# A change to a kernel

A Trainium2 kernel in Tile. Each change is traced through the code before it is run; then its result is given, and at the end why.

## The inputs

From the reference program:

~~~python
D_MODEL = 1024
BATCH = 1
SEQ = 512
DEPTH = 2
CHUNK = 64
RMS_EPS = 1e-6
DN_WIDTH = D_MODEL // 2
DN_DHEAD = 128
DN_HEADS = DN_WIDTH // DN_DHEAD
DN_CONV = 4
SA_WIDTH = D_MODEL // 4
SA_DHEAD = 64
SA_HEADS = SA_WIDTH // SA_DHEAD
SA_DKV = SA_DHEAD
IDX_HEADS = 4
IDX_DHEAD = 64
IDX_TOPK_MAX = 256
Q_BLOCK = 128
HG_WIDTH = D_MODEL // 4
HG_DHEAD = 64
HG_HEADS = HG_WIDTH // HG_DHEAD
D_MIX = DN_WIDTH + SA_WIDTH + HG_WIDTH
D_FF = 2816
FFN_CONV = 3
SPLIT_SIZES = (DN_WIDTH, DN_WIDTH, DN_WIDTH, DN_WIDTH, DN_HEADS, DN_HEADS,
               SA_WIDTH, SA_DKV, SA_DKV, IDX_HEADS * IDX_DHEAD, IDX_DHEAD, IDX_HEADS,
               HG_WIDTH, HG_WIDTH, HG_WIDTH, HG_WIDTH)
D_IN = sum(SPLIT_SIZES)
SPLIT_POINTS = tuple(int(p) for p in np.cumsum(SPLIT_SIZES)[:-1])
HEAD_DIM = 64
LRU_WIDTH = D_MODEL // 2
LRU_BLOCKS = LRU_WIDTH // HEAD_DIM
SB_HEADS = D_MODEL // 256
FOX_HEADS = D_MODEL // 256
SB_WIDTH = SB_HEADS * HEAD_DIM
CONV_WIDTH = 4
LRU_C = 8.0
def setup_inputs(seed=0):
    out = dict(first_inputs(seed))
    for name, value in second_inputs(seed + 1).items():
        if name != "x":
            out[name + "_2"] = value
    return out
def setup_inputs(seed=0):
    import zlib
    import numpy as np
    out = dict(_drawn_inputs(seed))
    spreads = {}
    factors = {'hg_lb': 7.337,
     'hg_norm': 2.996,
     'b_fgate_2': 34.216,
     'conv_b_2': 2.889,
     'b_rgate_2': 57.214,
     'b_igate_2': 32.888,
     'g_qk_2': 3.513}
    for name, (base, spread) in spreads.items():
        noise = np.random.default_rng([zlib.crc32(name.encode()), seed]).standard_normal(out[name].shape)
        drawn = base * np.exp(spread * noise) if base else spread * noise
        out[name] = __import__('jax').numpy.asarray(drawn.astype(out[name].dtype))
    for name, factor in factors.items():
        out[name] = (out[name] * factor).astype(out[name].dtype)
    return out
~~~

## The kernel

This version passes the check below. Parts that the changes do not touch are left out, as marked.

~~~python
from contextlib import ExitStack, contextmanager
import numpy as np
import concourse.bass as bass
import concourse.tile as tile
from concourse import mybir
F32 = mybir.dt.float32
F32R = mybir.dt.float32r
I32 = mybir.dt.int32
AF = mybir.ActivationFunctionType
ALU = mybir.AluOpType
AX = mybir.AxisListType
PSUM = bass.MemoryType.PSUM
MUL, ADD, SUB, MAX, MIN = ALU.mult, ALU.add, ALU.subtract, ALU.max, ALU.min
# ... lines 14 to 16 left out
NEG = -1.0e30
EPS = 1.0e-6
WBLK = 8
ALL = slice(0, 512)
HALVES = (slice(0, 256), slice(256, 512))
# ... lines 22 to 37 left out
TOKC = 332
NT2 = 16
FX0 = 12
TOKC2 = 516
def constants():
    p = np.arange(128)[:, None]
    ph = p % 64
# ... lines 45 to 57 stand in the diff
    c2.append(np.concatenate([one(np.broadcast_to(p == h, (128, 128))) for h in range(4)], 1))
    return np.eye(128, dtype=np.float32), np.concatenate(c1, 1), np.concatenate(c2, 1)
_ID, _K1, _K2 = constants()
WPRI = 100000
TOPC, HGC = 2.4, 0.34
FXC, SBC = 2.97, 0.28
CLK2 = {"F": 7.0, "S": 32.0, "U": 93.0}
# ... lines 65 to 73 left out
M1B = dict(mm=2, dn=3, sc=1, cx=2)
SCB = ("sc", "sc")
DOB = "sc"
TOPO = (1, 2, 3)
ATB = ("dn", "dn", "cx")
HFF = ([(f"g{d}", 1) for d in range(8)], [(f"g{d}", 1, 1) for d in range(8, 12)])
CLK = {"A": 10.94, "B": 55.01, "C": 60.87, "G": 117.0, "D": 49.46}
def build(tc, a, out, layers=(0, 1), blocks=(1, 2), parts=None, dbg=None):
    nc = tc.nc
    V, A, PE, G = nc.vector, nc.scalar, nc.tensor, nc.gpsimd
    es = ExitStack()
    ent = es.enter_context
    pers = ent(tc.tile_pool(name="pers", bufs=1))
    wp = ent(tc.tile_pool(name="wp", bufs=2))
# ... lines 88 to 91 left out
    psum = ent(tc.tile_pool(name="psum", bufs=1, space=PSUM, reuse_waits="tile"))
    drp = ent(tc.tile_pool(name="drp", bufs=1, space=bass.MemoryType.DRAM))
    def tt(o, x, y, op):
        return V.tensor_tensor(o, x, y, op=op)
    def ts(o, x, s1, op0, s2=None, op1=None):
        if op1 is None:
            return V.tensor_scalar(o, x, s1, None, op0=op0)
        return V.tensor_scalar(o, x, s1, s2, op0=op0, op1=op1)
    def stt(o, x, s, y, op0, op1):
        return V.scalar_tensor_tensor(o, x, s, y, op0=op0, op1=op1)
    def act(o, x, f, **kw):
        return A.activation(o, x, f, **kw)
    def mm(o, l, r, start=True, stop=True, **kw):
        return PE.matmul(o, l, r, start=start, stop=stop, **kw)
    def bc(x, n):
        return x.unsqueeze(len(x.shape)).to_broadcast([*x.shape, n])
    def dump(name, ap):
        if dbg is not None and name in dbg:
# ... lines 110 to 119 left out
        return psum.tile([128, 512], F32, tag=f"b{b}", name=name)
    def pst(tag="cx", name="ps"):
        turn = state["banks"][tag]
        turn.append(turn.pop(0))
        return bank(turn[-1], name)
# ... lines 125 to 135 left out
    ident = pers.tile([128, 128], F32, name="ident")
    ones = pers.tile([128, 1], F32, name="ones")
# ... lines 138 to 150 left out
    def c1(l, n, i=0, w=1):
# ... lines 152 to 154 left out
    def split_w(src, shape_n, tiles=None, ahead=WPRI):
        with tc.high_priority(offset=WPRI):
            st = wp.tile([128, WBLK * 128], F32, name="wst", bufs=3)
            nc.sync.dma_start(st[:, :shape_n].rearrange("p (k c) -> p k c", k=src.shape[1]), src)
        with tc.high_priority(offset=ahead):
            hi, lo = tiles or [wp.tile([128, WBLK * 128], F32R, name=n, bufs=2) for n in ("whi", "wlo")]
# ... lines 161 to 164 left out
    def lin(ps, blocks_, xs, order=None):
        n = sum(kt for _, kt, _ in blocks_)
        i = 0
        for k0, kt, src in blocks_:
            hi, lo = src if isinstance(src, tuple) else split_w(src, kt * 128)
# ... lines 170 to 177 left out
    def lin_tok(pss, src, c0, c1_, width, xs):
        n = c1_ - c0
        kb = (WBLK * 128) // n
        for k0 in range(0, KD, kb):
            kt = min(kb, KD - k0)
            hi, lo = split_w(src[:, k0:k0 + kt, c0:c1_], kt * n)
# ... lines 184 to 203 left out
        def slot(self, c=ALL):
# ... lines 205 to 212 left out
            self.q = self.pool.tile([128, 512], F32, tag=tag2, name="sq", bufs=bufs2)
# ... lines 214 to 217 left out
        def cols(self, ps, col, c=ALL):
# ... lines 219 to 230 left out
    def row_of(r, t, c=ALL):
        pr = pst(name="psr")
# ... lines 233 to 255 left out
    def make_h(nxt, d, x, row, pool, tags, c=ALL):
        hl = new_h(d)
        hi, lo, x, row = hl[0][:, c], hl[1][:, c], x[:, c], row[:, c]
# ... lines 259 to 276 left out
    def leave1(pool, l, full, tail, mgs, xs, tags, hts, nxt):
# ... lines 278 to 309 left out
        def update(i):
            c = HALVES[i]
            for d in range(KD):
                G.tensor_tensor(mgs[d][:, c], mgs[d][:, c], rbrow[:, c], op=MUL)
                tt(xs[d][:, c], xs[d][:, c], mgs[d][:, c], ADD)
                if nxt is None:
                    nc.sync.dma_start(out[:, d, c], xs[d][:, c])
                else:
                    make_h(nxt, d, xs[d], row, pool, hts[0], c)
                yield 1.0
        overlap(range(KD - nt, KD), part, take, rows, update, nxt, heads(pool, hts[1]))
        return xs, [new_h(d) for d in range(KD)], row
    class Mixed:
# ... lines 323 to 333 left out
        def finish(self, xs, nxt, hws):
# ... lines 335 to 338 left out
            def update(i):
                c = HALVES[i]
                row_of(rstd(self.yy.cols(pst(name="psn"), 0, c)), rbrow, c)
                yield 2.0
                for d in range(KD):
                    (V if d % 2 else G).tensor_tensor(mgs[i][d], mgs[i][d], rbrow[:, c], op=MUL)
                    tt(xs[d][:, c], xs[d][:, c], mgs[i][d], ADD)
                    if nxt is None:
                        nc.sync.dma_start(out[:, d, c], xs[d][:, c])
                    else:
                        make_h(nxt, d, xs[d], row, pool, (), c)
                    yield 1.0
# ... lines 351 to 369 left out
    def overlap(ds, part, take, rows, update, nxt, hws, early=False, lag=ROWC, half=0):
# ... lines 371 to 384 left out
    def heads(pool, tags):
        tiles = [None] * (4 - sum(n for _, _, n in tags) // 2)
        each = [t[:, i] for tag, bufs, n in tags
                for t in [pool.tile([128, n, WBLK * 128], F32R, tag=tag, name="hw", bufs=bufs)] for i in range(n)]
        return tiles + [each[i:i + 2] for i in range(0, len(each), 2)]
# ... lines 390 to 418 left out
    class Leave2:
# ... lines 420 to 436 left out
        def update(self, i):
            for d in range(KD if self.nxt else 0):
                make_h(self.nxt, d, self.xs[d], self.row, self.pool, self.hts[0], HALVES[i])
                yield 1.0
# ... lines 441 to 444 left out
        held = {}
# ... lines 446 to 451 left out
        held, pss = {}, {}
# ... lines 453 to 467 left out
    def ffn1(l, xs, hs, rb, nxt):
        with phase(f"f1_{l}", mm=6, cx=2) as R:
# ... lines 470 to 472 left out
            for j in range(NF):
# ... lines 474 to 476 left out
                for nt, ps in up_pair(wu, j, hs):
# ... lines 478 to 480 left out
                    act(c, u, AF.Copy, scale=c1(l, "fconv", 3 * nt + 2))
                    stt(c[:, 1:], u[:, :511], c1(l, "fconv", 3 * nt + 1), c[:, 1:], MUL, ADD)
                    stt(c[:, 2:], u[:, :510], c1(l, "fconv", 3 * nt), c[:, 2:], MUL, ADD)
                    y.append(c)
# ... lines 485 to 488 left out
                gs.append((g[:, 0], g[:, 1]))
# ... lines 490 to 495 left out
            tags = [((f"acc{i}", 1), ("sqx", 1) if i == 2 else ("sq", 2)) for i in range(3)]
            return leave1(R, l, down, (2, halves(lambda d: blocks_down(wd, d), gs, held3())), mgs, xs,
                          tags, HFF, nxt)
    def held3(pool=None):
        pairs = [[H[d + i].rearrange("p a t -> p (a t)") for i in range(2)] for d in range(0, KD, 2)]
        if pool is not None:
            pairs[:2] = heads(pool, [("hw0", 1, 2), ("hw1", 1, 2)])[2:]
        return pairs[:3], (None, None, pairs[3])
    def up_pair(w, j, hs):
        for i, nt in enumerate((j, NF + j)):
            yield nt, lin(pbig(), blocks_up(w, nt), hs) if j > 1 else state["head"][2 * j + i]
    def mix1(l, xs, hs, rb, nxt):
        with phase(f"m1_{l}", **M1B) as R:
            return mix1_in(l, xs, hs, nxt, R)
    def mix1_in(l, xs, hs, nxt, R):
        KC = R.tile([128, _K1.shape[1]], F32, name="k1c", bufs=1)
        with tc.high_priority(offset=WPRI):
# ... lines 513 to 521 stand in the diff
            return m.unsqueeze(1).to_broadcast([128, n, 64])
        if state["x"] == "sbuf":
            xd = drp.tile([128, KD, 512], F32, name=f"xd{l}")
            for d in range(KD):
                nc.sync.dma_start(xd[:, d], xs[d])
        else:
            xd = a["xT"]
        wt = a["w1t"][l]
        def proj(nt):
            return lin(pst("mm", "psl"), blocks_up(wt, nt), hs)
        N1 = R.tile([128, 4, TOKC], F32, name="n1", bufs=1)
        def tokens():
            pss = [pst(t, "pst") for t in ("mm", "mm", "cx", "dn")]
            lin_tok(pss, a["w1n"][l], 0, TOKC, TOKC, hs)
            for j in range(4):
                act(N1[:, j], pss[j][:, :TOKC], AF.Copy)
        om = [None] * 8
        def out_tile(k):
            if om[k] is None:
# ... lines 541 to 543 left out
        def dsa_index():
            qi = [R.tile([128, 512], F32, name=f"qi{t}", bufs=1) for t in range(2)]
            for q, ps in zip(qi, state["head"]):
                act(q, ps, AF.Copy)
            kk = R.tile([128, 512], F32, name="kk", bufs=1)
            act(kk, state["head"][2], AF.Copy)
            ks = R.tile([128, 512], F32, name="ks", bufs=1)
            nc.gpsimd.dma_start(ks[0:64], kk[64:128])
            nc.gpsimd.dma_start(ks[64:128], kk[0:64])
            sa.update(qi=qi, k=(kk, ks), ki=(ks, kk))
        def dsa_scores():
            wis = R.tile([128, 4, 4], F32, name="wis", bufs=1)
            ts(wis, N1[:, :, 328:332], 0.0625, MUL)
            for blk in TOPO:
                n = 128 * (blk + 1)
                w = R.tile([128, n], F32, name=f"sc{blk}", bufs=1)
                for h in range(4):
                    hf = slice(64 * (h % 2), 64 * (h % 2) + 64)
                    ps = pst()
                    mm(ps[:, :n], sa["qi"][h // 2][hf, blk * 128:blk * 128 + 128], sa["ki"][h % 2][hf, :n])
                    r = R.tile([128, 512], F32, name="dt", bufs=2)
                    act(r[:, :n], ps[:, :n], AF.Relu)
                    wi = wis[:, blk, h:h + 1]
                    if h == 0:
                        ts(w, r[:, :n], wi, MUL)
# ... lines 569 to 574 left out
        def dsa_top():
            for blk in TOPO:
# ... lines 577 to 582 left out
                ts(w, w, -2.5e38, ALU.is_gt, NEG, MUL)
                sa["b", blk] = w
        def dsa_q():
            sa["q"] = []
            for t in range(2):
                q = R.tile([128, 512], F32, tag=f"qi{t}", name=f"bq{t}", bufs=1)
                act(q, proj(BQ0 + t), AF.Copy, scale=0.125)
                sa["q"].append(q)
                yield 5.2
        def dsa_attend(t, blk):
            n = 128 * (blk + 1)
            q0 = slice(blk * 128, blk * 128 + 128)
            po = pst(ATB[2], name="pso")
            for hh in range(2):
                hf = slice(64 * hh, 64 * hh + 64)
                ps = pst(ATB[0])
                mm(ps[:, :n], sa["q"][t][hf, q0], sa["k"][hh][hf, :n])
                p = softmax(R, ps, n, sa["b", blk][:, :n])
                yield FBC * (1.6 + 0.6 * blk)
                pt = transpose_blocks(R, p, blk + 1, ATB[1])
                yield 1.0 + 0.2 * blk
                for kb in range(blk + 1):
                    mm(po[hf, :128], N1[:, kb, 256:320], pt[:, kb * 128:kb * 128 + 128], start=kb == 0,
                       stop=kb == blk)
                yield 0.2 + 0.2 * blk
            act(sa["q"][t][:, q0], po[:, :128], AF.Copy)
        dn = {}
        def dn_gates():
# ... lines 611 to 613 left out
            tt(z, N1[:, :, 324:328], c1(l, "dtb", 0, 4).unsqueeze(1).to_broadcast([128, 4, 4]), ADD)
            e = s16("de")
            act(e, z, AF.Abs)
            act(e, e, AF.Exp, scale=-1.0)
            act(e, e, AF.Ln, bias=1.0)
            stt(z, z, 0.0, e, MAX, ADD)
            ea = s16("dea")
            act(ea[:, 0], c1(l, "alog", 0, 4), AF.Exp)
            g = s16("dg")
            tt(g, z, ea[:, 0].unsqueeze(1).to_broadcast([128, 4, 4]), MUL)
            ts(g, g, -1.0, MUL)
            be = s16("dbe")
            act(be, N1[:, :, 320:324], AF.Tanh, scale=0.5)
            ts(be, be, 0.5, MUL, 0.5, ADD)
            bh = s16("dbh")
# ... lines 629 to 643 stand in the diff
            w = lambda t: c1(l, "dconv", (h * 3 + i) * 4 + t)
            y = R.tile([128, 512], F32, name="dy", bufs=2)
            act(y, ps, AF.Copy, scale=w(3))
            for t in range(3):
                s_ = 3 - t
# ... lines 649 to 735 stand in the diff
            for lv in range(1, 6):
# ... lines 737 to 805 stand in the diff
            act(sqv, src, AF.Square)
            v = sm.tile([128, 8], F32, name="v8")
            V.tensor_reduce(v[:, :n], sqv, axis=AX.X, op=ADD)
            ts(v[:, :n], v[:, :n], 1.0 / w, MUL, eps_, ADD)
            tt(O, src, bc(rsqrt(v[:, :n], n), w), MUL)
        def dn_out(p, j, O, r):
            for hh in range(2):
                act(O[:, hh], O[:, hh], AF.Copy, scale=r[:, 4 * (j % 2) + 2 * p + hh:4 * (j % 2) + 2 * p + hh + 1])
            po = pst(DOB)
            for hh in range(2):
# ... lines 816 to 824 stand in the diff
                split(out_tile(h), of32[:, hh], slice(j * 128, j * 128 + 128))
        def gate_tile(nt, dst):
            ps = proj(nt)
            y = R.tile([128, 512], F32, name="du", bufs=2)
            act(y, ps, AF.Tanh, scale=0.5)
            stt(dst, y, 1.0, ps, ADD, MUL)
        hg = {}
        def hg_in():
# ... lines 833 to 835 left out
            else:
                e = R.tile([128, 2, 2], F32, name="hle", bufs=1)
                raw = c1(l, "lb", 0, 4).rearrange("p (l t) -> p l t", t=2)
                tt(lb[:, 2:4], raw[:, 0], raw[:, 1], MAX)
                tt(e, raw, lb[:, 2:4].unsqueeze(1).to_broadcast([128, 2, 2]), SUB)
                act(e, e, AF.Exp)
                tt(lb[:, 0:2], e[:, 0], e[:, 1], ADD)
                V.reciprocal(lb[:, 0:2], lb[:, 0:2])
                tt(lb[:, 0:2], lb[:, 0:2], e[:, 1], MUL)
            ts(lb[:, 2:4], lb[:, 0:2], -1.0, MUL, 1.0, ADD)
            sc = R.tile([128, 512], F32, tag="R2", name="hsc", bufs=1)
# ... lines 847 to 854 stand in the diff
                th = R.tile([128, 512], F32, tag="du", name="th", bufs=2)
                act(th, ps, AF.Tanh, scale=0.5)
                stt(q, th, 1.0, ps, ADD, MUL)
                hg["q", t] = q
                yield 5.2
            for t in range(2):
                act(f[:, t], proj(CF0 + t), AF.Sigmoid)
                yield 5.2
            for t in range(2):
                ts(f[:, t], f[:, t], lb[:, 2 + t:3 + t], MUL, lb[:, t:t + 1], ADD)
                k = ks[:, t]
                ts(k, f[:, t], -1.0, MUL, 1.0, ADD)
# ... lines 867 to 872 left out
        def hg_intra(t):
            q, k, B = hg["q", t], hg["k", t], hg["B", t]
            At = R.tile([128, 8, 64], F32, tag="t1", name="hA", bufs=2)
            V.memset(At, 0.0)
            hg["A", t] = At
            for lv in range(6, -1, -1):
                if lv < 6:
                    h = 1 << lv
                    d = R.tile([128, 512], F32, tag="dy", name="hd", bufs=2)
                    v = lambda x: x.rearrange("p (n e c) -> p n e c", e=2, c=h)
                    Bv, dv = v(B), v(d)
                    ref = bc(Bv[:, :, 0, h - 1], h)
                    tt(dv[:, :, 0], ref, Bv[:, :, 0], SUB)
                    tt(dv[:, :, 1], Bv[:, :, 1], ref, SUB)
                    act(d, d, AF.Exp)
                    tt(dv[:, :, 0], dv[:, :, 0], v(k)[:, :, 0], MUL)
                    tt(dv[:, :, 1], dv[:, :, 1], v(q)[:, :, 1], MUL)
                    L, Rr, mask = d, d, kc[f"l{lv}"]
                else:
                    L, Rr, mask = k, q, kc["id"]
                for hh in range(2):
                    ps = pst()
                    kf = slice(64 * hh, 64 * hh + 64)
                    for n in range(8):
                        j, par = divmod(n, 2)
                        c = slice(n * 64, n * 64 + 64)
                        mm(ps[64 * par:64 * par + 64, j * 64:j * 64 + 64], L[kf, c], Rr[kf, c])
                    V.copy_predicated(At[:, 4 * hh:4 * hh + 4], rep8(mask, 4).bitcast(I32),
                                      ps[:, :256].rearrange("p (m c) -> p m c", c=64))
                yield HGC
        def hg_state(t):
# ... lines 904 to 906 left out
            d = R.tile([128, 512], F32, tag="dy", name="hd", bufs=2)
# ... lines 908 to 912 left out
            e = R.tile([128, 512], F32, tag="dy", name="hqd", bufs=2)
# ... lines 914 to 918 left out
            kdn = R.tile([128, 4, 128], F32, tag="R2", name="hkd", bufs=1)
            act(kdn.rearrange("p j k -> p (j k)"), pt, AF.Copy)
            pk = [pst(), pst()]
            for n in range(7):
                j, par = divmod(n, 2)
# ... lines 924 to 929 left out
            for n in range(1, 7):
                j, par = divmod(n, 2)
# ... lines 932 to 934 left out
        def hg_out(t, gs):
            po = pst(name="pho")
            At, Ss, e = hg["A", t], hg["S", t], hg["qd", t]
            for n in range(8):
                j, par = divmod(n, 2)
# ... lines 940 to 943 left out
            O = R.tile([128, 512], F32, tag="dy", name="hO", bufs=2)
            act(O, po, AF.Copy)
            Ov = O.rearrange("p (j h v) -> p j h v", h=2, v=64)
            for hh in range(2):
                kf = slice(64 * hh, 64 * hh + 64)
                pq = pst()
                for n in range(1, 8):
                    j, par = divmod(n, 2)
                    mm(pq[64 * par:64 * par + 64, j * 64:j * 64 + 64], e[kf, n * 64:n * 64 + 64], Ss[kf, n])
                pv = pq[:, :256].rearrange("p (j v) -> p j v", v=64)
                tt(Ov[0:64, 1:, hh], Ov[0:64, 1:, hh], pv[0:64, 1:], ADD)
                tt(Ov[64:128, :, hh], Ov[64:128, :, hh], pv[64:128], ADD)
            head_rms(O.rearrange("p (h d) -> p h d", d=64), O.rearrange("p (h d) -> p h d", d=64), 8, 64, 4 * EPS)
            pt = pst()
            for j in range(4):
                PE.transpose(pt[:, j * 128:j * 128 + 128], O[:, j * 128:j * 128 + 128], ident)
            stt(gs, pt, hg["gn"], gs, MUL, MUL)
            dump(f"oc{t}", gs)
        gn = R.tile([128, 2], F32, name="gn", bufs=1)
        ts(gn, col[1, l][:, C1["dnorm"]:C1["dnorm"] + 2], 0.5, MUL)
        dn["gn"], hg["gn"] = gn[:, 0:1], gn[:, 1:2]
        dn["z"] = False
        dn["v"] = R.tile([128, 16], F32, name="ov", bufs=1)
        zs = {}
# ... lines 968 to 973 left out
        def outputs():
            while not dn["z"]:
                yield 1.0
            for j in range(4):
                if j % 2 == 0:
                    while not {("O", 0, j + 1), ("O", 1, j + 1)} <= set(dn):
                        yield 1.0
                    v = sm.tile([128, 8], F32, name="ov")
                    ts(v, dn["v"][:, 4 * j:4 * j + 8], 1.0 / 128, MUL, EPS, ADD)
                    r = rsqrt(v, 8)
                for p in range(2):
                    dn_out(p, j, dn["O", p, j], r)
                    yield 2.0
                if j == 1:
                    done.add("delta")
        def gates():
            yield from dsa_q()
            for t in range(2):
                gs = R.tile([128, 512], F32, name="hgs", bufs=2)
                gate_tile(CG0 + t, gs)
# ... lines 994 to 1008 stand in the diff
                yield from hg_intra(t)
                yield from hg_state(t)
                hg_out(t, hg["gs", t])
                yield 5.0
            while not dn["z"]:
                yield 1.0
# ... lines 1015 to 1021 stand in the diff
            return lin((pst("mm", "psl") if state["mixer"] else pbig())[:, c], wo(d, c),
                       [(hi[:, c], lo[:, c]) for hi, lo in om])
        mixed = Mixed(R, l, mgs, part, [(("P", 1), ("dsq", 2)), (("R2", 1), ("dsq", 2)), (("t1", 2), ("dt", 2))])
        def first_half():
            while not {"delta", "sparse0", "sparse1", "hgrn"} <= done:
                yield 0.5
            yield from mixed.products(0)
# ... lines 1029 to 1031 left out
        def sparse(t):
            while len(sa.get("q", ())) < 2 or ("U", 1) not in dn:
                yield 0.5
            yield ATC * t
            for blk in range(4):
                while ("b", blk) not in sa:
                    yield 0.5
                yield from dsa_attend(t, blk)
                if blk % 2:
                    while not dn["z"]:
                        yield 1.0
                    c = HALVES[blk // 2]
                    split(out_tile(4 + t), sa["q"][t][:, c], c)
                    done.add(f"sparse{t}")
        state["mixer"] = True
        dsa_index()
        tokens()
        dn_gates()
        weave((CLK["A"], delta(0)), (CLK["B"], delta(1)), (CLK["C"], recurrence()), (CLK["G"], gates()), (CLK["D"], scores()), (0.0, sparse(0)), (0.0, sparse(1)),
              (0.0, outputs()), (0.0, first_half()))
        state["mixer"] = False
        for c in HALVES:
# ... lines 1054 to 1061 stand in the diff
        mx = sm.tile([128, 4], F32, name="mx")
        V.tensor_tensor_reduce(lg, ps[:, :n], bias, 1.0, -3.0e38, ADD, MAX, mx[:, 0:1])
        ts(mx[:, 1:2], mx[:, 0:1], -1.0, MUL)
        state["exp"] = act(lg, lg, AF.Exp, bias=mx[:, 1:2], accum_out=mx[:, 2:3])
        V.reciprocal(mx[:, 3:4], mx[:, 2:3])
        ts(lg, lg, mx[:, 3:4], MUL)
        return lg
    def transpose_blocks(R, p, nb, tag="cx"):
        pt = pst(tag)
        for kb in range(nb):
            PE.transpose(pt[:, kb * 128:kb * 128 + 128], p[:, kb * 128:kb * 128 + 128], ident)
        t = R.tile([128, 512], F32, name="pT", bufs=2)
        act(t[:, :nb * 128], pt[:, :nb * 128], AF.Copy)
        return t
    mods = {}
    def ada_row(pool):
        t = pool.tile([128, D], F32, name="crow", bufs=1)
        if "c" not in state:
            nc.sync.dma_start(t, a["c"].to_broadcast([128, D]))
# ... lines 1081 to 1086 left out
    def ada_step(l, n, row):
        if (l, "raw") not in mods:
            mods[l, "raw"] = pers.tile([128, 72], F32, name=f"mod{l}")
        st = wp.tile([128, WBLK * 128], F32, name="wst", bufs=3)
        nc.sync.dma_start(st, a["w_ada"][l, n])
        V.scalar_tensor_tensor(st, st, 1.0, row, op0=MUL, op1=MUL, accum_out=mods[l, "raw"][:, n:n + 1])
    ended = set()
    def ada_end(l, j):
        ended.add((l, j))
        m = mods[l, "raw"]
        r = slice(24 * j, 24 * j + 24)
        tt(m[:, r], m[:, r], c2(l, "bada", 24 * j, 24), ADD)
        sc, gt = m[:, 24 * j + 8:24 * j + 16], m[:, 24 * j + 16:24 * j + 24]
        stt(sc, sc, 1.0, c2(l, "gnorm", 8 * j, 8), ADD, MUL)
        f = 1.0 if j == 1 else 0.5
        ts(gt, gt, f, MUL, f, ADD)
# ... lines 1103 to 1151 left out
    def mix2_in(l, xs, hs, nxt, R):
        KC = R.tile([128, _K2.shape[1]], F32, name="k2c", bufs=1)
        with tc.high_priority(offset=WPRI):
            nc.sync.dma_start(KC, a["k2"])
        o = 0
        kc = {}
# ... lines 1158 to 1181 left out
        def attend(p, nb, hh, po, v0, q0):
            hf = slice(64 * hh, 64 * hh + 64)
# ... lines 1184 to 1189 left out
        def fox_in():
            pq = pst()
# ... lines 1192 to 1194 left out
            for i in range(4):
                ps = state["head"][i]
                tag, bufs = (("nsq", 2), ("nsq", 2), ("nacc", 1), ("pT", 2))[i]
                sq = R.tile([128, 512], F32, tag=tag, name="nsq", bufs=bufs)
# ... lines 1199 to 1207 left out
            for i in range(4):
                e = R.tile([128, 8, 64], F32, name="fe", bufs=2)
                V.tensor_copy(e, bc(r[:, 8 * i:8 * i + 8], 64))
                pr = pst()
# ... lines 1212 to 1217 left out
        def fox_gates():
# ... lines 1219 to 1231 left out
            one = R.tile([4, 512], F32, name="f1", bufs=1)
# ... lines 1233 to 1235 left out
            pn = pst()
# ... lines 1237 to 1247 left out
        def fox_attend(h):
            t, hh = divmod(h, 2)
            hf = slice(64 * hh, 64 * hh + 64)
# ... lines 1251 to 1253 left out
            po = fx["po", t]
# ... lines 1255 to 1278 left out
        def sb_attend(h, i):
            t, hh = divmod(h, 2)
            hf = slice(64 * hh, 64 * hh + 64)
            if hh == 0 and i == 0:
                sb["po", t] = pst("po", "pso")
            po = sb["po", t]
            for blk in (2 * i, 2 * i + 1):
# ... lines 1286 to 1289 left out
                be = R.tile([128, 512], F32, name="sbe", bufs=2)
# ... lines 1291 to 1294 left out
                E = R.tile([128, 512], F32, name="sbE", bufs=2)
# ... lines 1296 to 1318 left out
        def lru_in(t):
# ... lines 1320 to 1329 left out
            pr = pst("tp")
# ... lines 1331 to 1368 left out
        def stats(grp, tag, c=ALL):
            sq = [R.tile([128, 512], F32, tag=t, name="nsq", bufs=b)[:, c] for t, b in (("nacc", 1), ("nsq", 2))]
            acc = None
            for n, k in enumerate(grp):
                if n > 1:
                    sq[1] = R.tile([128, 512], F32, tag="nsq", name="nsq", bufs=2)[:, c]
# ... lines 1375 to 1456 left out
        def first_half():
            yield from wait("half")
# ... lines 1459 to 1473 left out
    def start(nxt):
        with phase("start", mm=2, cx=6) as R:
# ... lines 1476 to 1501 left out
            def update(i):
                for d in range(KD):
                    make_h(nxt, d, xs[d], row, R, [("ht", 4)], HALVES[i])
                    yield 1.0
# ... lines 1506 to 1508 left out
    st = start(parts[0])
    for p, nxt in zip(parts, list(parts[1:]) + [None]):
        st = {"m1": mix1, "f1": ffn1, "f2": ffn2, "m2": mix2}[p[0]](*p[1:], *st, nxt)
    es.close()
def pack(i):
# ... lines 1514 to 1532 left out
    t1, n1 = [], []
# ... lines 1534 to 1556 left out
    for l in range(2):
# ... lines 1558 to 1560 left out
        gn = i["g_norm_2"][l].reshape(3, 8, 128).transpose(2, 0, 1).reshape(128, 24)
# ... lines 1562 to 1590 left out
~~~

## The check

Each version is built for the chip and then run in the instruction-level simulator with its race detector on. The run must end, and the outputs must be finite and agree with the reference within bounds. A version can fail by a data race, a semaphore race, a deadlock, NaN or inf, wrong values, a read of memory that it has not written, or a refusal by the build. The simulator fills memory that was never written with NaN and refuses most reads of bytes that still belong to an earlier tile. Tile gives a tile its slot at its first write; tiles of one tag take their slots in the order in which the code first writes them, while other ready work may be reordered; a deadlock over slots is found when the kernel is built.

## Change 1, to the kernel above

~~~diff
--- before.py
+++ after.py
@@ -45,13 +45,10 @@
     f = np.arange(128)[None, :]
     f64 = np.arange(64)[None, :]
     one = lambda m: m.astype(np.float32)
-    same = (p // 64) == (f // 64)
-    c1 = [one(same), one(same & (p <= f)), one(same & (p > f)), one(ph <= f64), one(ph == f64),
-          np.where(f64 >= ph, 0.0, NEG).astype(np.float32)]
+    c1 = [one(p <= f), one(p > f), np.where(f >= p, 0.0, NEG).astype(np.float32), one(ph == f64)]
     for b in (1, 2, 4, 8, 16, 32):
         c1.append(one((ph // (2 * b) == f64 // (2 * b)) & (ph % (2 * b) < b) & (f64 % (2 * b) >= b)))
     c1.append(np.where((p < 64) & (f >= 64), NEG, 0.0).astype(np.float32))
-    c1.append(np.concatenate([one(p < 64), one(p >= 64)], 1))
     zero = np.zeros((128, 384), np.float32)
     c2 = [np.where(f > p, NEG, 0.0).astype(np.float32), one(f < p), zero, one(f >= p),
           np.concatenate([one(p < 64), one(p >= 64)], 1)]
@@ -513,9 +510,8 @@
             nc.sync.dma_start(KC, a["k1"])
         o = 0
         kc = {}
-        for n, w in (("same", 128), ("upto", 128), ("after", 128), ("tri", 64), ("id", 64), ("cbias", 64),
-                     ("l0", 64), ("l1", 64), ("l2", 64), ("l3", 64), ("l4", 64), ("l5", 64), ("first", 128),
-                     ("half", 2)):
+        for n, w in (("upto", 128), ("after", 128), ("cbias", 128), ("id", 64), ("l0", 64), ("l1", 64), ("l2", 64),
+                     ("l3", 64), ("l4", 64), ("l5", 64), ("first", 128)):
             kc[n] = KC[:, o:o + w]
             o += w
         def rep8(m, n=8):
@@ -629,15 +625,14 @@
             ts(bh, be, 0.5, MUL)
             ps = pst()
             gf = g.rearrange("p j h -> p (j h)")
-            ls = (kc["upto"], kc["after"], kc["half"][:, 0:1].to_broadcast([128, 128]),
-                  kc["half"][:, 1:2].to_broadcast([128, 128]))
+            ls = (kc["upto"], kc["after"], ones.to_broadcast([128, 128]))
             for i, m in enumerate(ls):
                 mm(ps[:, 16 * i:16 * i + 16], m, gf)
             G = s16("dG")
             V.tensor_copy(G.rearrange("p j h -> p (j h)"), ps[:, :16])
-            E = R.tile([128, 4, 4, 4], F32, name="dE", bufs=1)
-            act(E.rearrange("p a j h -> p (a j h)"), ps[:, :64], AF.Exp)
-            dn.update(g=g, be=be, bh=bh, G=G, E=E)
+            E = R.tile([128, 3, 4, 4], F32, name="dE", bufs=1)
+            act(E.rearrange("p a j h -> p (a j h)"), ps[:, :48], AF.Exp)
+            dn.update(be=be, bh=bh, G=G, E=E)
         def dn_conv(h, i, dst):
             nt = DN0 + 3 * h + i
             ps = state["head"][3] if nt == DN0 else proj(nt)
@@ -649,87 +644,87 @@
                 stt(y[:, s_:], ps[:, :512 - s_], w(t), y[:, s_:], MUL, ADD)
             u = R.tile([128, 512], F32, name="du", bufs=2)
             act(u, y, AF.Tanh, scale=0.5)
-            stt(dst, u.rearrange("p (n c) -> p n c", c=64), 1.0, y.rearrange("p (n c) -> p n c", c=64), ADD, MUL)
-        kqE = [None] * 4
-        MQ = [None] * 2
+            stt(dst, u, 1.0, y, ADD, MUL)
+        KQ, CC, MQ, UF, TB = {}, {}, {}, {}, {}
+        def blk(j):
+            return slice(j * 128, j * 128 + 128)
         def dn_head(h):
-            KQ = R.tile([128, 2, 8, 64], F32, name="KQ", bufs=2)
-            VT = R.tile([128, 8, 64], F32, tag="dsq", name="VT", bufs=2)
-            for i, dst in ((0, KQ[:, 1]), (1, KQ[:, 0]), (2, VT)):
+            p, hh = divmod(h, 2)
+            kq = KQ[h] = R.tile([128, 2, 512], F32, name=f"KQ{h}", bufs=1)
+            VT = R.tile([128, 512], F32, tag="dsq", name="VT", bufs=2)
+            for i, dst in ((0, kq[:, 1]), (1, kq[:, 0]), (2, VT)):
                 dn_conv(h, i, dst)
                 yield 5.2
-            g, be, bh, G, E = dn["g"], dn["be"], dn["bh"], dn["G"], dn["E"]
+            be, bh, G, E = dn["be"], dn["bh"], dn["G"], dn["E"]
             v8 = sm.tile([128, 8], F32, name="v8")
             for i in range(2):
                 pn = pst("dn")
                 for j in range(4):
-                    PE.transpose(pn[:, j * 128:j * 128 + 128],
-                                 KQ[:, 1 - i, 2 * j:2 * j + 2].rearrange("p n c -> p (n c)"), ident)
+                    PE.transpose(pn[:, blk(j)], kq[:, 1 - i, blk(j)], ident)
                     sq = R.tile([128, 128], F32, name="osq", bufs=2)
-                    act(sq, pn[:, j * 128:j * 128 + 128], AF.Square, accum_out=v8[:, 4 * i + j:4 * i + j + 1])
+                    act(sq, pn[:, blk(j)], AF.Square, accum_out=v8[:, 4 * i + j:4 * i + j + 1])
             ts(v8, v8, 4.0e-6, ADD)
             ri = rsqrt(v8, 8)
-            CC = R.tile([128, 6, 4], F32, name="CC", bufs=2)
+            cc = CC[h] = R.tile([128, 5, 4], F32, name=f"CC{h}", bufs=1)
             rk = ri[:, 4:8]
-            ts(CC[:, 5], ri[:, 0:4], 128.0 ** -0.5, MUL)
-            tt(CC[:, 0], CC[:, 5], E[:, 0, :, h], MUL)
-            tt(CC[:, 4], rk, be[:, :, h], MUL)
-            tt(CC[:, 1], CC[:, 4], E[:, 0, :, h], MUL)
-            tt(CC[:, 2], rk, E[:, 1, :, h], MUL)
-            V.tensor_copy(CC[:, 3], rk)
+            ts(cc[:, 4], ri[:, 0:4], 128.0 ** -0.5, MUL)
+            tt(cc[:, 0], cc[:, 4], E[:, 0, :, h], MUL)
+            tt(cc[:, 3], rk, be[:, :, h], MUL)
+            stt(cc[:, 1], cc[:, 3], -1.0, E[:, 0, :, h], MUL, MUL)
+            tt(cc[:, 2], rk, E[:, 1, :, h], MUL)
             kd = X[:, h].rearrange("p (j k) -> p j k", k=128)
             for j in range(4):
-                act(kd[:, j], pn[:, j * 128:j * 128 + 128], AF.Copy, scale=CC[:, 2, j:j + 1])
-            R1 = R.tile([128, 4, 64], F32, tag="dr", name="R1", bufs=2)
-            tt(R1, rep8(kc["tri"], 4), bc(g[:, :, h], 64), MUL)
+                act(kd[:, j], pn[:, blk(j)], AF.Copy, scale=cc[:, 2, j:j + 1])
             pg = pst("dn")
-            mm(pg[:, :256], kc["same"], R1.rearrange("p j c -> p (j c)"))
-            dS = R.tile([128, 4, 64], F32, name="dS", bufs=2)
-            tt(dS, pg[:, :256].rearrange("p (j c) -> p j c", c=64), bc(G[:, :, h], 64), SUB)
-            tt(dS, dS, rep8(kc["cbias"], 4), ADD)
+            for j in range(4):
+                PE.transpose(pg[:, blk(j)], G[:, j, h:h + 1].to_broadcast([128, 128]), ident)
+            dS = R.tile([128, 4, 128], F32, name="dS", bufs=1)
+            tt(dS, pg.rearrange("p (j c) -> p j c", c=128), bc(G[:, :, h], 128), SUB)
+            tt(dS, dS, kc["cbias"].unsqueeze(1).to_broadcast([128, 4, 128]), ADD)
             act(dS, dS, AF.Exp)
-            tt(dS, dS, bc(CC[:, 3], 64), MUL)
+            tt(dS, dS, bc(rk, 128), MUL)
             yield 2.0
-            R2 = R.tile([128, 8, 64], F32, name="R2", bufs=1)
-            tt(R2, rep8(kc["id"]), bc(CC[:, 4:6].rearrange("p a j -> p (a j)"), 64), MUL)
+            while p and ("U", 0) not in dn:
+                yield 1.0
+            pk = pst("dn")
+            for j in range(4):
+                mm(pk[:, blk(j)], kq[:, 0, blk(j)], kq[:, 0, blk(j)])
+            t1 = R.tile([128, 4, 128], F32, name="t1", bufs=2)
+            tt(t1, pk.rearrange("p (j c) -> p j c", c=128), dS, MUL)
             pr = pst("dn")
-            mm(pr, kc["same"], R2.rearrange("p j c -> p (j c)"))
-            pk = pst("dn")
-            for n in range(8):
-                j, par = divmod(n, 2)
-                mm(pk[64 * par:64 * par + 64, j * 128:j * 128 + 128], KQ[:, 0, n], KQ[:, :, n])
-            t1 = R.tile([128, 4, 2, 64], F32, name="t1", bufs=2)
-            pkv = pk.rearrange("p (j a c) -> p j a c", a=2, c=64)
-            prv = pr.rearrange("p (a j c) -> p a j c", a=2, c=64)
-            if MQ[h // 2] is None:
-                MQ[h // 2] = R.tile([128, 2, 2, 4, 64], F32, name=f"MQ{h // 2}", bufs=1)
-            for i in range(2):
-                tt(t1[:, :, i], pkv[:, :, i], dS, MUL)
-                tt(MQ[h // 2][:, i, h % 2], t1[:, :, i], prv[:, i], MUL)
+            for j in range(4):
+                PE.transpose(pr[:, blk(j)], cc[:, 3, j:j + 1].to_broadcast([128, 128]), ident)
+            prv = pr.rearrange("p (j c) -> p j c", c=128)
+            if hh == 0:
+                MQ[p] = R.tile([128, 2, 4, 128], F32, name=f"MQ{p}", bufs=1)
+                UF[p] = R.tile([128, 8, 128], F32, name=f"UF{p}", bufs=1)
+                TB[p] = R.tile([128, 2, 8, 64], F32, name="TNb", bufs=1)
+            m = slice(4 * hh, 4 * hh + 4)
+            for of in (0, 64):
+                hf = slice(of, of + 64)
+                tt(TB[p][hf, 0, m], t1[hf, :, hf], prv[hf, :, hf], MUL)
+            tt(UF[p][0:64, m, 64:128], t1[0:64, :, 64:128], prv[0:64, :, 64:128], MUL)
+            pq = pst("dn")
+            for j in range(4):
+                mm(pq[:, blk(j)], kq[:, 0, blk(j)], kq[:, 1, blk(j)])
+            tt(MQ[p][:, hh], pq.rearrange("p (j c) -> p j c", c=128), dS, MUL)
             yield 2.0
             pv = pst("dn")
             for j in range(4):
-                PE.transpose(pv[:, j * 128:j * 128 + 128], VT[:, 2 * j:2 * j + 2].rearrange("p n c -> p (n c)"), ident)
+                PE.transpose(pv[:, blk(j)], VT[:, blk(j)], ident)
             vb = X[:, 4 + h].rearrange("p (j k) -> p j k", k=128)
             for j in range(4):
-                act(vb[:, j], pv[:, j * 128:j * 128 + 128], AF.Copy, scale=bh[:, j, h:h + 1])
+                act(vb[:, j], pv[:, blk(j)], AF.Copy, scale=bh[:, j, h:h + 1])
             dn["kd", h], dn["vb", h] = kd, vb
-            kqE[h] = R.tile([128, 4, 4, 64], F32, name=f"kqE{h}", bufs=1)
-            for i in range(2):
-                pw = pst("dn")
-                for j in range(4):
-                    PE.transpose(pw[:, j * 128:j * 128 + 128], CC[:, i, j:j + 1].to_broadcast([128, 128]), ident)
-                dst = kqE[h][:, :, 1:3] if i == 0 else kqE[h][:, :, 0:4:3]
-                tt(dst, KQ[:, 1 - i].rearrange("p (j e) c -> p j e c", e=2),
-                   pw.rearrange("p (j e c) -> p j e c", e=2, c=64), MUL)
-                yield 1.0
+            yield 1.0
         def dn_inverse(p):
-            MT = MQ[p][:, 0].rearrange("p h j c -> p (h j) c")
+            MT, U = TB[p][:, 0], TB[p][:, 1]
             def flat(x):
                 return x.rearrange("p m c -> p (m c)")
-            TN = R.tile([128, 2, 8, 64], F32, name=f"TN{p}", bufs=1)
+            TN = R.tile([128, 2, 8, 64], F32, name="TNa", bufs=1)
             T, N = TN[:, 0], TN[:, 1]
-            U = R.tile([128, 8, 64], F32, name=f"U{p}", bufs=1)
+            lo, up = slice(0, 64), slice(64, 128)
+            G.memset(UF[p][up, :, lo], 0.0)
             tt(U, MT, rep8(kc["l0"]), MUL)
             stt(U, U, -1.0, rep8(kc["id"]), MUL, ADD)
             V.transpose(flat(T), flat(U))
@@ -737,69 +732,84 @@
                 tt(N, MT, rep8(kc[f"l{lv}"]), MUL)
                 ps = pst("dn")
                 for m in range(8):
-                    for hf in (slice(0, 64), slice(64, 128)):
+                    for hf in (lo, up):
                         mm(ps[hf, m * 64:m * 64 + 64], N[hf, m], T[hf, m])
                 P = R.tile([128, 8, 64], F32, name="P", bufs=1)
                 act(flat(P), ps, AF.Copy)
                 ps = pst("dn")
                 for m in range(8):
-                    for hf in (slice(0, 64), slice(64, 128)):
+                    for hf in (lo, up):
                         mm(ps[hf, m * 64:m * 64 + 64], P[hf, m], U[hf, m])
                 tt(U, U, ps.rearrange("p (m c) -> p m c", c=64), SUB)
                 if lv < 5:
                     V.transpose(flat(T), flat(U))
                 yield 4.5
-            dn["U", p] = U
+            V.transpose(flat(T)[lo], flat(U)[lo])
+            V.tensor_copy(T[32:64, :, 0:32], T[0:32, :, 32:64])
+            V.memset(T[0:32, :, 32:64], 0.0)
+            for hf in (lo, up):
+                act(UF[p][hf, :, hf], U[hf], AF.Copy)
+            ps = pst("dn")
+            for m in range(8):
+                mm(ps[up, m * 64:m * 64 + 64], UF[p][lo, m, up], T[lo, m])
+            P = R.tile([128, 8, 64], F32, name="P", bufs=1)
+            act(flat(P)[up], ps[up], AF.Copy)
+            ps = pst("dn")
+            for m in range(8):
+                mm(ps[lo, m * 64:m * 64 + 64], P[up, m], U[up, m])
+            act(UF[p][lo, :, up], ps[lo].rearrange("p (m c) -> p m c", c=64), AF.Copy, scale=-1.0)
+            yield 4.5
+            dn["U", p] = UF[p]
         def dn_scan(p):
             st = None
-            for n in range(8):
-                j, par = divmod(n, 2)
-                hf, of = slice(64 * par, 64 * par + 64), slice(64 - 64 * par, 128 - 64 * par)
-                if n == 0:
+            hs = (2 * p, 2 * p + 1)
+            for j in range(4):
+                if j == 0:
                     O = R.tile([128, 2, 128], F32, name=f"dO{p}", bufs=1)
-                elif par == 0:
+                else:
                     O = X[:, 4 + 2 * p:6 + 2 * p, (j - 1) * 128:j * 128]
-                r = R.tile([128, 2, 128], F32, tag=f"dr{p}", name="dr", bufs=1)
                 u = R.tile([128, 2, 128], F32, tag=f"dU{p}", name="dU", bufs=1)
                 pa = pst(SCB[p], "pa")
+                pu, po = ([pa[:, i + hh * 128:i + hh * 128 + 128] for hh in range(2)] for i in (0, 256))
+                r = [dn["vb", h][:, j] for h in hs]
+                if j:
+                    for i, o in ((0, pu), (1, po)):
+                        for hh, h in enumerate(hs):
+                            mm(o[hh], KQ[h][:, i, blk(j)], st[:, hh])
+                    rt = R.tile([128, 2, 128], F32, tag="dr", name="dr", bufs=1)
+                    for hh, h in enumerate(hs):
+                        stt(rt[:, hh], pu[hh], CC[h][:, 1, j:j + 1], r[hh], MUL, ADD)
+                        r[hh] = rt[:, hh]
+                    for hh, h in enumerate(hs):
+                        act(O[:, hh], po[hh], AF.Copy, scale=CC[h][:, 0, j:j + 1])
                 for hh in range(2):
-                    h = 2 * p + hh
-                    vb = dn["vb", h][hf, j]
-                    if n:
-                        mm(pa[:, hh * 128:hh * 128 + 128],
-                           kqE[h][:, j, 2 * par:2 * par + 2].rearrange("p a c -> p (a c)"), st[:, hh],
-                           start=hh == 0, stop=False, skip_group_check=True)
-                        tt(r[hf, hh], vb, pa[hf, hh * 128:hh * 128 + 128], SUB)
+                    mm(pu[hh], UF[p][:, hh * 4 + j], r[hh])
+                act(u, pa[:, :256].rearrange("p (h d) -> p h d", d=128), AF.Copy)
+                if j < 3:
+                    for hh, h in enumerate(hs):
+                        mm(pu[hh], dn["kd", h][:, j], u[:, hh])
+                for hh in range(2):
+                    mm(po[hh], MQ[p][:, hh, j], u[:, hh])
+                if j < 3:
+                    s2 = R.tile([128, 2, 128], F32, name=f"dS{p}", bufs=2)
+                    for hh, h in enumerate(hs):
+                        if j:
+                            stt(s2[:, hh], st[:, hh], dn["E"][:, 2, j, h:h + 1], pu[hh], MUL, ADD)
+                        else:
+                            V.tensor_copy(s2[:, hh], pu[hh])
+                    st = s2
+                for hh, h in enumerate(hs):
+                    w = CC[h][:, 4, j:j + 1]
+                    if j:
+                        stt(O[:, hh], po[hh], w, O[:, hh], MUL, ADD)
                     else:
-                        V.tensor_copy(r[hf, hh], vb)
+                        act(O[:, hh], po[hh], AF.Copy, scale=w)
+                yield 4.0
+                dn["O", p, j] = O
                 for hh in range(2):
-                    mm(pa[hf, hh * 128:hh * 128 + 128], dn["U", p][hf, hh * 4 + j], r[hf, hh], start=hh == 0,
-                       stop=False, skip_group_check=True)
-                act(u[hf], pa[hf, :256].rearrange("p (h d) -> p h d", d=128), AF.Copy)
-                for hh in range(2):
-                    h = 2 * p + hh
-                    mm(pa[of, hh * 128:hh * 128 + 128], MQ[p][hf, 1, hh, j], u[hf, hh], start=not n and hh == 0,
-                       stop=False, skip_group_check=True)
-                    if n < 7:
-                        mm(pa[:, 256 + hh * 128:384 + hh * 128], dn["kd", h][hf, j], u[hf, hh], start=False,
-                           stop=False, skip_group_check=True)
-                act(O[of], pa[of, :256].rearrange("p (h d) -> p h d", d=128), AF.Copy)
-                if n < 7:
-                    s2 = R.tile([128, 2, 128], F32, name=f"dS{p}", bufs=2)
-                    up = pa[:, 256:512].rearrange("p (h d) -> p h d", d=128)
-                    if n:
-                        tt(s2, st, bc(dn["E"][:, 2 + par, j, 2 * p:2 * p + 2], 128), MUL)
-                        tt(s2, s2, up, ADD)
-                    else:
-                        V.tensor_copy(s2, up)
-                    st = s2
-                yield 4.0
-                if par:
-                    dn["O", p, j] = O
-                    for hh in range(2):
-                        sq = R.tile([128, 128], F32, name="osq", bufs=2)
-                        c = 8 * (j // 2) + 4 * (j % 2) + 2 * p + hh
-                        act(sq, O[:, hh], AF.Square, accum_out=dn["v"][:, c:c + 1])
+                    sq = R.tile([128, 128], F32, name="osq", bufs=2)
+                    c = 8 * (j // 2) + 4 * (j % 2) + 2 * p + hh
+                    act(sq, O[:, hh], AF.Square, accum_out=dn["v"][:, c:c + 1])
         def head_rms(src, O, n, w, eps_=EPS):
             sq = R.tile([128, 512], F32, name="dsq", bufs=2)
             sqv = sq[:, :n * w].rearrange("p (h d) -> p h d", d=w)
@@ -816,9 +826,7 @@
                 PE.transpose(po[:, hh * 128:hh * 128 + 128], O[:, hh], ident)
             pov = po[:, :256].rearrange("p (h t) -> p h t", t=128)
             of32 = R.tile([128, 2, 128], F32, name="dof", bufs=1)
-            for hf, of in ((0, 64), (64, 0)):
-                stt(of32[:, :, of:of + 64], pov[:, :, hf:hf + 64], dn["gn"],
-                    zs[p][:, :, j * 128 + of:j * 128 + of + 64], MUL, MUL)
+            stt(of32, pov, dn["gn"], zs[p][:, :, blk(j)], MUL, MUL)
             for hh in range(2):
                 h = 2 * p + hh
                 dump(f"oa{h}{j}", of32[:, hh])
@@ -847,8 +855,8 @@
             V.memset(sc, 1.0)
             V.memset(sc[:, 0:512:64], 0.0)
             f = R.tile([128, 2, 512], F32, name="hf", bufs=1)
-            qs = R.tile([128, 2, 512], F32, tag="KQ", name="hq", bufs=2)
-            ks = R.tile([128, 2, 512], F32, tag="KQ", name="hk", bufs=2)
+            qs = R.tile([128, 2, 512], F32, tag="hqk", name="hq", bufs=2)
+            ks = R.tile([128, 2, 512], F32, tag="hqk", name="hk", bufs=2)
             for t in range(2):
                 q = qs[:, t]
                 ps = proj(CQ0 + t)
@@ -994,15 +1002,15 @@
                 hg["gs", t] = gs
                 yield 5.2
             for p in range(2):
-                while ("U", p) not in dn:
+                while ("U", 1) not in dn:
                     yield 1.0
-                zs[p] = R.tile([128, 2, 512], F32, tag=f"TN{p}", name="zs", bufs=1)
+                zs[p] = R.tile([128, 2, 512], F32, tag="TN" + "ab"[p], name="zs", bufs=1)
                 for hh in range(2):
                     gate_tile(AZ0 + 2 * p + hh, zs[p][:, hh])
                     yield 5.2
             dn["z"] = True
         def recurrence():
-            while kqE[3] is None:
+            while ("vb", 3) not in dn:
                 yield 1.0
             yield from hg_in()
             for t in range(2):
@@ -1015,7 +1023,7 @@
             for t in range(2):
                 split(out_tile(6 + t), hg["gs", t])
             done.add("hgrn")
-        mo = [R.tile([128, 4, 256], F32, tag=f"kqE{i}", name=f"mo{i}", bufs=1) for i in range(4)]
+        mo = [R.tile([128, 4, 256], F32, tag=f"KQ{i}", name=f"mo{i}", bufs=1) for i in range(4)]
         mgs = [[mo[2 * i + d // 4][:, d % 4] for d in range(KD)] for i in range(2)]
         wo = twice(a["w_out1"][l])
         def part(d, c):
@@ -1054,8 +1062,8 @@
             for d in (slice(0, 4), slice(4, 8)):
                 nc.sync.dma_start(X[:, d, c], xd[:, d, c])
         state["x"] = "sbuf"
-        hws = heads(R, [(t, b, 1) for t, b in (("MQ0", 1), ("MQ1", 1), ("KQ", 2), ("KQ", 2), ("hf", 1), ("TN0", 1),
-                                               ("TN1", 1), ("n1", 1))])
+        hws = heads(R, [(t, b, 1) for t, b in (("MQ0", 1), ("MQ1", 1), ("hqk", 2), ("hqk", 2), ("hf", 1), ("TNa", 1),
+                                               ("TNb", 1), ("n1", 1))])
         return mixed.finish([X[:, d] for d in range(KD)], nxt, hws)
     def softmax(R, ps, n, bias):
         lg = R.tile([128, 512], F32, name="dt", bufs=2)[:, :n]
~~~

### Trace

1. The hunks in order.
 - `constants`: `same`, `tri`, `half` go; `upto` and `after` lose the `same` mask; `cbias` becomes 128-wide.
 - `mix1_in` table: 11 names instead of 14.
 - `dn_gates`: `E` becomes [128,3,4,4]; the third sum uses `ones`; `g` is no longer stored.
 - `dn_conv`: flat 512-column `dst`.
 - `dn_head`: tags `KQ0..3`, `CC0..3`, `dS` (1 buf), `MQ{p}`, `UF{p}`, `TNb`; "dn" banks; a new wait on `("U", 0)`.
 - `dn_inverse`: tag `TNa`, U inside `TB`, plus a block step that extends 64 to 128.
 - `dn_scan`: 4 trips, one "sc" bank each, tag `dr`.
 - `dn_out`: one `stt`.
 - `hg_in`, `gates`, `recurrence`, `mo`, `hws`: tags `hqk`, `TNa/TNb`, `KQ{i}`, and changed waits.

2. Constants. Producer widths are 128,128,128,64,6×64,128 = 960. The consumer reads upto, after, cbias (128 each), id 64, l0..l5, first 128 = 960, in the same order. `KC` takes its width from `_K1.shape[1]`. Every printed use of `kc["same"]`, `kc["tri"]` and `kc["half"]` is removed by the diff. Closed.

3. Gates. `mm(ps[:, 16 * i:16 * i + 16], m, gf)` computes m.T @ g: `p <= f` gives the inclusive sum over 128 tokens, `p > f` the suffix, and ones the total. `ones` is a [128,1] persistent tile; its fill is in a left-out line. Three blocks give 48 columns, and `ps[:, :48]` is what Exp reads. `dn["g"]` has no remaining printed reader.

4. Does `G` in `dn_inverse` mean the decay tile? `G.memset(UF[p][up, :, lo], 0.0)` stands in a function that does not bind G. `dn_gates` and `dn_head` bind their own locals only, so this G is `nc.gpsimd`. Its target is SBUF, legal for that engine. Likewise `blk` is a local or a parameter in the dsa and sparse code, so `blk(j)` in `dn_head`, `dn_scan` and `dn_out` reaches the function.

5. `dn_head` arithmetic. The transpose of `G[:, j, h:h+1].to_broadcast([128, 128])` gives G[c] on every row. Minus G[p] plus `cbias` this is non-positive for c>=p and about -1e30 below, so Exp is finite or 0. `ri[:, 0:4]` is q (i=0 transposes `kq[:, 1]`), and `ri[:, 4:8]` is k. The last `pn` is k, which is what `kd` scales. `cc` rows 0..4 are all written. `rk` lives in a small tile, but its last read `bc(rk, 128)` comes before the first following yield. Each `tt` has at most one PSUM input (`pk`, `prv`, `pq` or `pg`), as the Trainium skill's PSUM page requires.

6. Is all of `UF` written before the scan reads it? Quadrants (row, column): lo/up by the `tt` on `UF[p][0:64, m, 64:128]` for m=0:4 and 4:8; up/lo by the memset; lo/lo and up/up by `act(UF[p][hf, :, hf], U[hf], AF.Copy)`. All 8 blocks are covered. `TB[:, 0]` gets both diagonal halves for both heads. `TB[:, 1]` is U, written by the l0 product before any read.

7. Inverse, final step. With I+M = [[A,0],[C,B]], U holds A^-T in lo and B^-T in up, and UF lo/up holds C^T. The first matmul gives C·T[lo], so T[lo] must be A^-1. Vector transposes only 32×32 blocks, per the Trainium skill's VectorE page. After it, U12^T sits at rows 0:32, columns 32:64. The copy moves it to rows 32:64, columns 0:32, and the memset clears its old place, after the copy. T is then the true transpose. The second matmul gives P.T @ U[up] = A^-T C^T B^-T, stored with scale -1.0, as required. Only `ps[up]` then `ps[lo]` are written and read; `P[up]` likewise.

8. Can the copy from partitions 0:32 to 32:64 hang Vector? The skill's hang clause needs an instruction with two SBUF tensor inputs in different quadrants; this copy has one input. The matmuls' operands share row start 0, or share 64. Closed.

9. Scan, trips 0, 1, 3. Trip 0: r is vb block 0, u = UF.T @ r, pu = kd.T u becomes the state, O lies in `dO{p}`. Trip 1: pu = K·S, po = Q·S; rt = pu·cc1 + vb with cc1 negative; O is seeded with cc0·po; u, kd and MQ follow; s2 = st·E[2] + pu. O lies in X block 0, whose vb was last read in trip 0. Trip 3 skips kd and s2; O lies in block 2. MQ keeps c>=p, so it includes the diagonal, and `w` = cc4 supplies the q scale.

10. PSUM bits: pu and po share a bank, and every matmul keeps start=True. The skill says that this clears bits, not data, over the bank. No matmul accumulates, so each overwrites its 128 columns. Tile orders the repeated writes to pu behind Scalar's and Vector's reads.

11. Slots. `TNb` has one buffer: TB[0], TB[1], then zs[1]. TB[1] is created after `while p and ("U", 0) not in dn`, so all accesses to TB[0] precede it in the code. zs waits for `("U", 1)`. `TNa` goes T of p=0, T of p=1, zs[0]. Could delta(1) starve at that wait? delta(0) sets `("U", 0)` without needing delta(1). `dr` and `pa` are used wholly between yields.

12. Does `dS` with one buffer interleave between pairs? Clocks 10.94 and 55.01 put heads 0 and 1 at about 11 to 52, before head 2. The weave body is left out, so this rests on the clocks alone.

13. `mo` on `KQ{i}`: 4×256 = 2×512. `mo[0]` and `mo[1]` are first written in `first_half` (`mo[2]` and `mo[3]` later), after "delta", "hgrn" and both sparse flags, which need `dn["z"]`, 20.8 units of gate work after `("U", 1)`; the last scan needs 16. The `hqk` tiles and the eight `hws` tags each hold at least 1024 floats.

14. Space, in bytes per partition before Tile's padding: KC -520, E -64, CC +128, dr -3072, UF over U +4096; KQ plus kqE against hqk plus KQ0..3 is equal. Net is about +568. The full total cannot be formed.

15. `dn_out`: the old halves were swapped because O was stored at `of`; the new O is in token order, so one `stt` over `blk(j)` matches.

16. No fault was found. The riskiest new access is the scan's full read of `UF[p][:, hh * 4 + j]`; `act(UF[p][lo, :, up], ..., scale=-1.0)` completes it before `dn["U", p]` is set. Residual risk is the 568 bytes and the left-out weave. The forecast is a pass.

Verdict before the run: it passes the check (chance of passing: 83 in 100).

### Result

The version passed the check. It also gave the right result on a Trainium2 chip.

## Why change 1 passed

A near version deadlocked:

~~~text
DeadlockException: Deadlock detected!
Tile ps_1530 (needed by I-1531, InstMatmult from kernel.py::102) is waiting for a slot of tag 'b4' of pool 'psum' (bufs=1); all of that tag's slots are held by ps_1496.
Tile TNb_1503 (needed by I-1504, InstTensorTensor from kernel.py::92) is waiting for a slot of tag 'TNb' (without tag= or offset=, a tile's tag is its name) of pool 'm1_0' (bufs=1); all of that tag's slots are held by TNb_796.
Tile ps_1847 (needed by I-1848, InstMatmult from kernel.py::102) is waiting for a slot of tag 'b3' of pool 'psum' (bufs=1); all of that tag's slots are held by ps_1783.
[cut]
~~~

From that version to this one:

~~~diff
--- before.py
+++ after.py
@@ -685,4 +685,6 @@
             tt(dS, dS, bc(rk, 128), MUL)
             yield 2.0
+            while p and ("U", 0) not in dn:
+                yield 1.0
             pk = pst("dn")
             for j in range(4):
~~~

The tightest place is tag `TNb`. It has one slot, and `TB[p] = R.tile([128, 2, 8, 64], F32, name="TNb", bufs=1)` serves both pairs. If the second tile is first written in code before the last access to the first, that write waits for the slot, and the build deadlocks when the remaining accesses to the first need something, such as a PSUM bank, that is held behind the waiting write. `while p and ("U", 0) not in dn:` prevents that: `dn["U", p] = UF[p]` comes after the last use of `TB[0]`'s U in `dn_inverse`.

By the printed yields (the bodies of `delta` and the weave are left out), head 2 reaches the wait near 55.01 + 15.6 + 2.0 = 72.6. Pair 0's inverse ends near 10.94 + 41.2 + 27.0 = 79.1. The wait therefore acts on this schedule.

Without it, the message shows `TNb_1503` waiting for `TNb_796`, and `ps_1530` waiting for bank `b4`, held by `ps_1496`. Likely `ps_1496` is head 2's `pr`, whose first reader is the blocked write into `TB[1]`; the product `pk` is drained earlier, into `t1`. Likely `ps_1530` belongs to pair 0's inverse, whose remaining work would free `TNb_796`; the message does not name these roles.

The wait also stands before `pk = pst("dn")`, so a waiting head 2 holds neither that product's bank nor that of `pr`. The rule, that a slot goes to a tag's tiles in the code's first-write order and a cycle over slots is found at build, comes from the check's text; the message shows waits that fit such a cycle.

The trace in hindsight. Step 11 decided it: it names the single `TNb` slot and the wait that puts every `TB[0]` access first, which is what the near version's deadlock confirms. Step 16 nevertheless ranks the read of `UF` as riskiest.

Step 13's "the eight `hws` tags" is false: there are eight entries and seven tags, since `hqk` appears twice with two buffers. Its 20.8 and 16, step 2's 960 and, before Tile pads each slot to 32 bytes, step 14's net 568 bytes recount correctly.

Steps 12 and 13 rested on clocks with the weave left out. Step 11's claim that `delta(0)` needs nothing from `delta(1)` rested on the left-out body of `delta`. The pass settles the slot order and space for this build, and the chip gave the right result.

To carry over. When interleaved generators share a one-slot tag, and the earlier tile's remaining work needs what the later generator holds (here PSUM banks), check that the later generator waits for the earlier tile's last access in code order, and that it does so before taking those banks.
